# A change to a kernel

A Trainium2 kernel in raw Bass. Each change is traced through the code before it is run; then its result is given, and at the end why.

## The inputs

From the reference program:

~~~python
D_MODEL = 1024
BATCH = 1
SEQ = 256
DEPTH = 2
GRID_W = 64
CTX_LEN = 256
HEAD_DIM = 64
NORM_EPS = 1e-6
POOL_WIDTH = D_MODEL // 4
POOL_WINDOWS = (2, 4, 8, 16)
POOL_GROUP = POOL_WIDTH // 4
GLA_WIDTH = D_MODEL // 4
GLA_DK = 64
GLA_DV = 64
GLA_HEADS = GLA_WIDTH // GLA_DV
GLA_GATE_RANK = 16
GLA_GATE_NORM = 16.0
GLA_CHUNK = 64
ATTN_WIDTH = D_MODEL // 2
ATTN_Q_HEADS = ATTN_WIDTH // HEAD_DIM
ATTN_KV_HEADS = ATTN_Q_HEADS // 4
ATTN_KV_WIDTH = ATTN_KV_HEADS * HEAD_DIM
Q_BLOCK = 128
ROPE_THETA = 10000.0
MLP_HIDDEN = 4 * D_MODEL
IN_SIZES = (POOL_WIDTH,
            GLA_HEADS * GLA_DK, GLA_HEADS * GLA_DK,
            GLA_WIDTH, GLA_WIDTH,
            GLA_GATE_RANK, GLA_GATE_RANK,
            ATTN_WIDTH, ATTN_KV_WIDTH, ATTN_KV_WIDTH)
IN_WIDTH = sum(IN_SIZES)
MIX_WIDTH = POOL_WIDTH + GLA_WIDTH + ATTN_WIDTH
FOX_HEADS = 4
FOX_HEAD_DIM = 64
MOBA_HEADS = 4
MOBA_HEAD_DIM = 64
MOBA_BLOCK = 256
MOBA_TOPK = 3
MOBA_Q_CHUNK = 32
MLA_HEADS = 8
def setup_inputs(seed=0):
    out = dict(first_inputs(seed))
    for name, value in second_inputs(seed + 1).items():
        if name != "x":
            out[name + "_2"] = value
    return out
def setup_inputs(seed=0):
    import zlib
    import numpy as np
    out = dict(_drawn_inputs(seed))
    spreads = {}
    factors = {'g_mix': 3.351,
     's_pool': 3.046,
     'b_gate': 8.0,
     'g_gla': 8.0,
     'g_q': 8.0,
     'g_k': 8.0,
     'g_q_lat_2': 4.394}
    for name, (base, spread) in spreads.items():
        noise = np.random.default_rng([zlib.crc32(name.encode()), seed]).standard_normal(out[name].shape)
        drawn = base * np.exp(spread * noise) if base else spread * noise
        out[name] = __import__('jax').numpy.asarray(drawn.astype(out[name].dtype))
    for name, factor in factors.items():
        out[name] = (out[name] * factor).astype(out[name].dtype)
    return out
~~~

## The kernel

This version passes the check below. Parts that the changes do not touch are left out, as marked.

~~~python
import math
import numpy as np
import concourse.bass as bass
from concourse import mybir
from contextlib import ExitStack
D = 1024
P = 128
KT = D // P
L = 2
S = 256
TS = S // P
MODC = 512
# ... lines 13 to 37 left out
    at, out = 0, {}
# ... lines 39 to 47 left out
    at = sum(BATCHES[:b])
# ... lines 49 to 58 left out
    def take(m):
        got = mods[:m]
        del mods[:m]
        return got
# ... lines 63 to 81 left out
    at, out = [0] * NSLOT, {}
# ... lines 83 to 88 left out
def in1_jobs(l):
    out = []
    for c, (c0, c1) in enumerate(CH1):
        for t in range(4):
# ... lines 93 to 95 left out
            out.append((c, t, lo, hi, "s" if (l, len(out)) == (1, 1) else "va"[len(out) % 2]))
# ... lines 97 to 104 left out
def pairs1(l):
    return [(2 * s + q, hp, 256 * s) for s in range(2 if l < L - 1 else 1) for q in range(TS) for hp in range(4)]
# ... lines 107 to 122 left out
STEPS2 = [(kind, part[0], part[1]) for kind in ("fox", "moba")
# ... lines 124 to 127 left out
SCALE2 = {"fox": 1.0, "moba": 0.125, "mla": 96.0 ** -0.5}
# ... lines 129 to 134 left out
def trunks(nc, a, out):
# ... lines 136 to 139 left out
    X_AXIS = mybir.AxisListType.X
    ctx = ExitStack()
    with ctx:
# ... lines 143 to 150 left out
        actT_r = nc.alloc_sbuf_tensor_at("actT_r", [P, KT, 512], f32r, offset=base)
        ring_r = nc.alloc_sbuf_tensor_at("ring_r", [P, NSLOT, SLOT], f32r, offset=base + 4 * KT * 512)
        arena_r = nc.alloc_sbuf_tensor_at("arena_r", [P, ARENA], f32r, offset=base + 4 * (KT * 512 + NSLOT * SLOT))
        X = sb("X", [P, 4, D])
        params = sb("params", [P, 3972])
# ... lines 156 to 171 left out
        sqq = params[:, 3008:3520].rearrange("p (a n) -> p a n", a=2)
        sqk = params[:, 3520:3648]
        rot = [params[:, 3648 + 160 * i:3808 + 160 * i].rearrange("p (h f) -> p h f", f=16) for i in range(2)]
# ... lines 175 to 189 left out
        def carve(start, *shape, buf=arena):
            n = int(np.prod(shape))
            v = buf[:, start:start + n]
            assert start + n <= ARENA, (start, shape)
            if len(shape) == 2:
                v = v.rearrange("p (a b) -> p a b", a=shape[0])
            elif len(shape) == 3:
                v = v.rearrange("p (a b c) -> p a b c", a=shape[0], b=shape[1])
            return v
        xn = carve(0, 4, D)
        u = carve(0, 4, AV)
        V1 = carve(4 * AV, 4, P)
        M = carve(8320, KT, 512)
        mT = carve(8320 + 6 * 512, 2, 512)
        gate1 = t5
        bT = zspare[:, :].rearrange("p (j n) -> p j n", j=4)
        def mixer_views(l):
            own = SPLITS.index(("out1", l, 1)) % 2
            at, rest_at = WHI + SLOT * own, WHI + SLOT * (1 - own)
            qi = [carve(rest_at + 3072, 4, P), carve(at + 2560, 4, P)]
            return (carve(at, 4, 2, P), carve(at + 1024, 4, 2, P), carve(rest_at, 4, 512), carve(at + 2048, 4, P), qi,
                    carve(rest_at, 4, 512), carve(rest_at + 2048, 4, 256), carve(rest_at + 3584, 4, 32),
                    carve(rest_at + 3712, 16), carve(rest_at + 3728, 2, P))
        VIEWS1 = [mixer_views(l) for l in range(L)]
        def features(t):
            at, by = (AQ, 256) if t % 2 == 0 else (GK, 512)
            rows = u[:, :, at:at + 2 * by].rearrange("p f (d x) -> p f d x", d=2)[:, :, :, 0:256]
            return rows[:, 0:2], *[rows[:, f].rearrange("p d (h n) -> p d h n", h=2) for f in range(4)]
# ... lines 218 to 220 left out
        hid_hi = carve(0, 4, KT, P, buf=arena_r)
        hid_lo, hid_lo_r = carve(4096, 4, KT, P), carve(4096, 4, KT, P, buf=arena_r)
        act_lo, act_lo_r = carve(8320, KT, 512), carve(8320, KT, 512, buf=arena_r)
        act2_lo, act2_lo_r = actT[:, :, S:2 * S], actT_r[:, :, S:2 * S]
        tmpx = params[:, 0:1024].rearrange("p (a n) -> p a n", a=2)
        y2 = params[:, 0:2048].rearrange("p (t n) -> p t n", t=2)
        lat = carve(0, 2, LAT)
        cqT = carve(840, 2, S)
# ... lines 229 to 235 stand in the diff
        qfT = carve(5136, 4, S)
        kfT = carve(6160, 4, S)
        SP = carve(7184, 2, 512)
        ql = carve(8208, 2, 768)
        kc = carve(9744, 2, 768)
# ... lines 241 to 248 stand in the diff
        ggcol = cols[:, 92:108].rearrange("p (l k) -> p l k", l=2)
        diag2 = params[:, 2560:3328].rearrange("p (a n) -> p a n", a=6)
        sq2a = actT[:, 5, :]
        small2 = params[:, PAR2_SMALL_AT:PAR2_SMALL_AT + 388]
        mix_hi2 = [carve(8208, 4, S, buf=arena_r), carve(0, 4, S, buf=arena_r)]
        mix_lo2 = [carve(9232, 4, S, buf=arena_r), carve(1024, 4, S, buf=arena_r)]
        hid2_hi = carve(0, 22, S, buf=arena_r)
        hid2_lo, hid2_lo_r = carve(5632, 22, S), carve(5632, 22, S, buf=arena_r)
        sg2 = params[:, 2048:2560].rearrange("p (a n) -> p a n", a=2)
        junk2 = params[:, 2560:3072]
        bank = [ctx.enter_context(nc.psum_tensor(f"bank{i}", [P, 512], f32)) for i in range(5)]
        twin = ctx.enter_context(nc.psum_tensor("twin", [P, 2, 512], f32))
# ... lines 261 to 263 left out
        names = """cons_in slot_read par_in ga_in m_filled t5_stored t5_in out_stored
            v_filled v_emptied a_filled a_emptied s_filled s_emptied g_filled g_emptied v_step a_step
# ... lines 266 to 269 left out
        (cons_in, slot_read, par_in, ga_in, m_filled, t5_stored, t5_in, out_stored,
         v_filled, v_emptied, a_filled, a_emptied, s_filled, s_emptied, g_filled, g_emptied, v_step, a_step,
# ... lines 272 to 306 left out
        def par(at, name):
            s, n = at[name]
            return params[:, s:s + n]
        def par1(name):
            return par(p1at, name)
        def par2(name):
            s, n = p2at[name]
            s += PAR2_SMALL_AT - PAR2_BIG if s >= PAR2_BIG else 0
            return params[:, s:s + n]
# ... lines 316 to 335 left out
        gf = params[:, 1024:2048]
        mark = {}
# ... lines 338 to 340 left out
        def updates(kind, l):
            if kind == "par1":
                return sum(2 * len(tiles1(i)) for i in range(l))
            return updates("par1", L) + TS + 2 * TS * l
        block = ctx.enter_context(nc.Block())
        @block.sync
        def _(sp):
# ... lines 348 to 350 left out
            for key in LOADS:
                kind, l, c = key
                if kind == "par1":
                    if l > 0:
                        sp.wait_ge(x_ready, updates(kind, l))
                    sp.dma_start(params[:, 0:p1n], a["par1"][l]).then_inc(par_in, 16)
# ... lines 357 to 361 left out
                if kind == "par2b":
# ... lines 363 to 365 left out
                    sp.dma_start(params[:, 0:PAR2_BIG], a["par2"][l, :, 0:PAR2_BIG]).then_inc(par_in, 16)
# ... lines 367 to 408 left out
            for t in range(TS):
                sp.wait_ge(x_ready, updates("par2", L) - TS + 1 + t)
                sp.dma_start(out[0, t * P:(t + 1) * P, :], X[:, t, :]).then_inc(out_stored, 16)
            sp.wait_ge(out_stored, 16 * TS)
        @block.tensor
        def _(pe):
# ... lines 415 to 419 left out
            def take(r):
                banks, filled, emptied = rings[r]
                if k[r] >= len(banks):
                    pe.wait_ge(emptied, k[r] - len(banks) + 1)
                k[r] += 1
                return banks[(k[r] - 1) % len(banks)], filled
# ... lines 426 to 443 left out
            def through():
                k["unread"] += k["open"]
                k["open"] = 0
            def weights(key):
                through()
                pe.wait_ge(w_ready, SPLITS.index(key) + 1)
                k["open"] = 1
                return upper(key), lower(key)
# ... lines 452 to 455 left out
            def linear(out_, lhs, rhs, inc, order=range(KT), mixed=False, between=None):
                for i in order:
                    if between and i in INSIDE:
                        between(i)
                    if mixed:
                        pe.wait_ge(act_ready, nth(act_ready))
                    if k["turned"]:
                        who = actp_ready if i % 2 else act_ready
                        pe.wait_ge(who, nth(who))
                        k["turned"] -= 1
                    three(out_, lhs(i), rhs(i), i == order[0], i == order[-1], inc if i == order[-1] else None)
# ... lines 467 to 510 left out
                turn(tiles, "va", lambda ft, t: normal(n)[:, t, ft * P:(ft + 1) * P])
                k["turned"] = KT
            def done(r, n):
                pe.wait_ge(rings[r][2], n)
# ... lines 515 to 681 left out
            def mixer1(l):
# ... lines 683 to 687 left out
                done("s", k["s"])
                done("g", k["g"])
                at1["p"] = k["p"]
                done("a", mark["qT", l, 1])
                done("v", mark["qT", l, 3])
# ... lines 693 to 722 left out
                done("p", k["p"])
            def layer1(l):
# ... lines 725 to 729 left out
                for j, (c, t, lo, hi, r) in enumerate(in1_jobs(l)):
                    if l > 0 and j == 2:
                        normed([2, 3], 2 * l)
                    if c != last_c:
                        last_c, w = c, weights(("in1", l, c))
                    b, filled = take(r)
                    linear(b[:, 0:hi - lo], lambda i: [x[:, i, t * P:(t + 1) * P] for x in (actT_r, act_lo_r)],
# ... lines 737 to 741 left out
                through()
# ... lines 743 to 745 left out
                for half in range(2):
                    w = weights(("out1", l, half))
                    for t in tiles1(l):
                        b, filled = take("v")
                        linear(b[:, :], lambda i: [x[:, i, t * P:(t + 1) * P] for x in (actT_r, act_lo_r)],
# ... lines 751 to 755 left out
                if l == 0:
                    k["turned"] = KT
                    w = weights(("up1", 0, 0))
                    open_ = [take("s") for _ in range(2)]
                    def one_half(m, s, inc):
                        c = slice(S * s, S * s + S)
                        linear(open_[m][0][:, c], lambda i: [x[:, i, m * P:(m + 1) * P] for x in w],
                               lambda i: [x[:, i, c] for x in (actT_r, act_lo_r)], inc)
# ... lines 764 to 769 left out
                for q in range(4):
                    for c in (2 * q, 2 * q + 1):
                        if (l, c) != (0, 0):
                            w = weights(("up1", l, c))
                        for m in range(4):
# ... lines 775 to 779 left out
                            b, filled = take("va"[m % 2])
                            linear(b[:, 0:n], lambda i: [x[:, i, m * P:(m + 1) * P] for x in w],
                                   lambda i: [x[:, i, 0:n] for x in (actT_r, act_lo_r)], filled)
# ... lines 783 to 786 left out
                    for half in range(2):
                        w = weights(("down1", l, 2 * q + half))
# ... lines 789 to 799 left out
                through()
            def layer2(l):
                normed([0, 1], 2 * (L + l))
                def project(c, t):
                    c0, c1 = CH2[c]
                    if t == 0:
                        mark["w2"] = weights(("in2", l, c))
                    w = mark["w2"]
                    b, filled = take("va"[t])
                    linear(b[:, 0:c1 - c0], lambda i: [x[:, i, t * P:(t + 1) * P] for x in (actT_r, act2_lo_r)],
                           lambda i: [x[:, i, :] for x in w], filled)
                    mark["in2", l, c, t] = k["va"[t]]
                    if t == TS - 1:
                        through()
                def turned_heads(src, tok, rows, hp, r):
                    b, filled = take(r)
                    for e in range(2):
                        for t in range(TS):
                            tr(b[0:rows, S * e + t * P:S * e + (t + 1) * P], src(t, 2 * hp + e),
                               filled if e == 1 and t == 1 else None)
                    mark[tok, l, r, hp] = k[r]
                def scores(j):
                    kind, hs, q = STEPS2[j]
                    n = P * (q + 1)
                    for hp in sorted({h // 2 for h in hs}):
                        for r in "va":
                            done(r, mark[kind, l, r, hp])
                    b, filled = take("s")
                    for e, h in enumerate(hs):
# ... lines 829 to 835 stand in the diff
                def weights_turned(j):
                    pe.wait_ge(p2_ready, nth(p2_ready))
                    b, filled = take("a")
                    for c in range(4):
                        tr(b[:, c * P:(c + 1) * P], SP[:, j % 2, c * P:(c + 1) * P], filled if c == 3 else None)
                    mark["PT2", l, j] = k["a"]
                def values(j):
                    kind, hs, q = STEPS2[j]
                    done("a", mark["PT2", l, j])
                    b, filled = take("v")
                    for e, h in enumerate(hs):
                        v_ = vv[:, :, h, :] if kind == "mla" else vfm[:, :, h + 4 * (kind == "moba"), :]
# ... lines 848 to 850 left out
                def pair_turned(pr):
                    b, filled = take("v")
                    for i in range(2):
                        ft = 2 * pr + i
                        for t in range(TS):
# ... lines 856 to 864 left out
                for c in range(2):
                    for t in range(TS):
                        project(c, t)
# ... lines 868 to 874 left out
                for i in range(2):
                    for t in range(TS):
                        tr(b[:, S * i + t * P:S * i + (t + 1) * P], lat[:, t, CQ + i * P:CQ + (i + 1) * P],
                           filled if i == 1 and t == 1 else None)
                b, filled = take("v")
# ... lines 880 to 887 stand in the diff
                    for src, r in ((qa, "v"), (ka, "a")):
                        turned_heads(lambda t, h: src[:, 4 * t + h, :], "fox", 66, hp, r)
                pe.wait_ge(par_in, nth(par_in, 16))
                done("v", mark["lat", l])
                wq = par2("w_uq").rearrange("p (k n) -> p k n", k=2)
                wkv = par2("w_ukv")
                for t in range(TS):
# ... lines 895 to 897 left out
                                 lambda i: wq[:, i, 384 * n:384 * (n + 1)], filled, 2)
                    for n in range(2):
                        b, filled = take("a")
                        mm(b[:, :], ckvT[:, t * P:(t + 1) * P], wkv[:, 512 * n:512 * (n + 1)], inc=filled)
                mark["kv", l] = k["a"]
# ... lines 903 to 913 stand in the diff
                weights_turned(1)
                scores(2)
                scores(3)
                project(3, 1)
                done("v", mark["in2", l, 3, 0])
                done("a", mark["in2", l, 3, 1])
                for j in range(AHEAD, len(STEPS2) + AHEAD):
# ... lines 921 to 926 left out
                    if j == AHEAD:
                        pe.wait_ge(heads_ready, nth(heads_ready))
                        done("a", mark["kv", l])
                    if j in (AHEAD, AHEAD + 1):
                        for hp in (2 * (j - AHEAD), 2 * (j - AHEAD) + 1):
                            for src, r in ((ql, "v"), (kc, "a")):
                                turned_heads(lambda t, h: src[:, t, 96 * h:96 * h + 96], "mla", 96, hp, r)
# ... lines 934 to 947 left out
                done("v", mark["mix2", l, 2])
                w = weights(("out2", l, 0))
                banks = [take("v") for t in range(TS)]
# ... lines 951 to 958 left out
                done("a", mark["mix2", l, 3])
# ... lines 960 to 963 left out
                w = weights(("out2", l, 1))
                for t in range(TS):
                    b, filled = take("v")
                    linear(b[:, :], mixed(t), lambda i: [x[:, i, :] for x in w], filled)
                mark["y", l, 1] = k["v"]
                normed([0, 1], 2 * (L + l) + 1)
                for c in range(F2 // 256):
                    w = weights(("up2", l, c))
                    for m in range(2):
                        b, filled = take("s")
                        for g in range(2):
                            linear(b[:, S * g:S * (g + 1)],
                                   lambda i: [x[:, i, S * g + m * P:S * g + (m + 1) * P] for x in w],
                                   lambda i: [x[:, i, 0:S] for x in (actT_r, act2_lo_r)], filled if g == 1 else None)
                for half in range(2):
                    banks = [take("v") for t in range(TS)]
                    mark["y", l, 2 + half] = k["v"]
                    for c, (k0, k1) in enumerate(HC2):
                        w = weights(("down2", l, 3 * half + c))
# ... lines 983 to 990 left out
                through()
# ... lines 992 to 1008 left out
        def _(dve):
# ... lines 1010 to 1012 left out
            def step(ins, signal=v_step):
                ins.then_inc(signal, 1)
                dve.wait_ge(signal, nth(signal))
            def filled(r="v"):
                banks, s = {"v": (VB, v_filled), "s": (SB, s_filled), "g": (GB, g_filled)}[r]
                n = nth(s)
                dve.wait_ge(s, n)
                return banks[(n - 1) % len(banks)]
            def emptied(ins, r="v"):
                ins.then_inc(v_emptied if r == "v" else s_emptied, 1)
# ... lines 1023 to 1036 left out
            def mod_columns(b):
# ... lines 1038 to 1042 left out
                for vec in range(2):
                    step(tt(modc[:, b % 2, 0:n, :, vec], src[:, 0:n, :, vec], of, ALU.add),
                         v_emptied if vec == 1 else v_step)
# ... lines 1046 to 1059 left out
            def norm_tile(t, n):
                dve.wait_ge(sq_ready, nth(sq_ready))
                rstd([(t, 1, D)])
                step(v.tensor_scalar(normal(n)[:, t, :], X[:, t, :], rs[:, t:t + 1], None, ALU.mult), xn_ready)
# ... lines 1064 to 1142 left out
            def beside_in1(l, j):
# ... lines 1144 to 1160 left out
                if t in tiles1(l):
                    dve.wait_ge(a_emptied, mark["job", l, j - 1][1])
# ... lines 1163 to 1173 left out
            def heads(l):
# ... lines 1175 to 1181 left out
                dve.wait_ge(a_emptied, mark["qT", l, 1])
            def decays(l, tiles):
                ke4 = VIEWS1[l][2]
                for t in tiles:
                    dve.wait_ge(a_emptied, mark["dec", l, t])
# ... lines 1187 to 1205 left out
            def differences(l, t):
                dve.wait_ge(a_emptied, mark["bT", l, t])
# ... lines 1208 to 1284 left out
            def mixer1(l):
# ... lines 1286 to 1292 left out
                for i in range(n + 1):
                    if i + 1 < n:
                        largest1(l, i + 1)
                    for t in tiles:
                        w = WEIGHTED1[l][t]
                        if i == w:
                            if t == 0:
                                dve.wait_ge(a_emptied, mark["gT", l])
# ... lines 1301 to 1354 left out
            def layer1(l):
# ... lines 1356 to 1359 left out
                for j, (c, t, lo, hi, r) in enumerate(in1_jobs(l)):
# ... lines 1361 to 1368 left out
                    if r == "v":
# ... lines 1370 to 1374 left out
                        step(v.tensor_copy(u[:, t, c0 + lo:c0 + hi], b[:, 0:hi - lo]), v_emptied)
# ... lines 1376 to 1404 left out
                tiles = slice(0, len(tiles1(l)))
                for q in range(4):
                    for c in (2 * q, 2 * q + 1):
                        if l > 0:
                            split(after(("up1", l, c)))
                        for m in range(4):
# ... lines 1411 to 1414 left out
                            if m % 2 == 0 and (l, c, m) != (0, 0, 0):
                                b = filled()
                                step(v.tensor_scalar(low, b[:, 0:n].rearrange("p (t n) -> p t n", n=P), 0.0, None,
                                                     ALU.max), v_emptied)
# ... lines 1419 to 1446 left out
            def final_sum(t):
                dve.wait_ge(rstd_ready, nth(rstd_ready))
                step(v.scalar_tensor_tensor(out=X[:, t, :], in0=X[:, t, :], scalar=rs[:, t:t + 1], in1=gf,
                                            op0=ALU.mult, op1=ALU.mult), x_ready)
            def scaled(t, n):
                dve.wait_ge(rstd_ready, nth(rstd_ready))
                step(v.tensor_scalar(normal(n)[:, t, :], X[:, t, :], rs[:, t:t + 1], None, ALU.mult), xn_ready)
            def last_norms():
                c = slice(MODC, D)
                for t in range(TS):
                    b = filled()
                    step(tt(tmpx[:, t, :], b[:, :], GA[:, t // 2, c], ALU.mult), v_emptied)
                    step(tt(X[:, t, c], X[:, t, c], tmpx[:, t, :], ALU.add), x_ready)
# ... lines 1460 to 1472 left out
            def residual2(keys, behind):
                dve.wait_ge(ga_in, nth(ga_in, 32))
                for half in range(2):
                    c = slice(half * MODC, (half + 1) * MODC)
# ... lines 1477 to 1481 left out
                    for t in range(TS):
# ... lines 1483 to 1491 left out
                        step(tt(y2[:, t, c], b[:, :], GA[:, 0, c], ALU.mult), v_emptied)
                        if half == 1:
                            dve.wait_ge(rstd_ready, nth(rstd_ready))
                            step(v.scalar_tensor_tensor(out=X[:, t, :], in0=y2[:, t, :], scalar=rs[:, t:t + 1],
                                                        in1=X[:, t, :], op0=ALU.mult, op1=ALU.add), x_ready)
                for t in range(TS):
                    behind(t)
            def layer2(l):
                turned([0, 1], act2_lo, act2_lo_r)
# ... lines 1501 to 1503 left out
                step(v.tensor_copy(lat[:, 0, :], b[:, 0:LAT]), v_emptied)
                dve.wait_ge(a_emptied, mark["in2", l, 0, 1])
# ... lines 1506 to 1509 left out
                for t in range(TS):
# ... lines 1511 to 1516 left out
                for t in range(TS):
                    for i, (c0, c1, g) in enumerate(((CQ, CKV, "g_q_lat"), (CKV, KR, "g_kv_lat"))):
                        x = lat[:, t, c0:c1]
                        step(v.scalar_tensor_tensor(out=x, in0=x, scalar=rs[:, 2 * i + t:2 * i + t + 1],
                                                    in1=par2(g), op0=ALU.mult, op1=ALU.mult),
                             lat_ready if t == 1 and i == 1 else v_step)
                split(after(("in2", l, 1)))
                dve.wait_ge(flog_ready, nth(flog_ready))
                step(tt(lf[:, :, :], lf[:, :, :], lft[:, :, :], ALU.subtract), lf_ready)
                b = filled()
                step(v.tensor_scalar(qa[:, 0:4, 0:64], b[:, 0:256].rearrange("p (h c) -> p h c", h=4), 0.125, None,
                                     ALU.mult))
                step(v.tensor_copy(ka[:, 0:4, 0:64], b[:, 256:512].rearrange("p (h c) -> p h c", h=4)), v_emptied)
                step(v.memset(qa[:, :, 64:65], 1.0))
                step(v.memset(ka[:, :, 65:66], 1.0))
                b = filled("g")
                step(v.tensor_scalar(ka[:, :, 64:65], bc(b[:, 0:8], 2, 1), -1.0, None, ALU.mult))
                step(v.tensor_copy(qa[:, :, 65:66], bc(b[:, 0:8], 2, 1)), g_emptied)
                step(v.memset(vfm[:, :, :, 64:65], 1.0))
                step(v.memset(vv[:, :, :, 64:65], 1.0), qa_ready)
                b = filled()
                step(v.tensor_copy(cqT[:, :, :], b[:, :].rearrange("p (k n) -> p k n", k=2)), v_emptied)
# ... lines 1539 to 1546 stand in the diff
                                       b[0:rows, :].rearrange("p (h n) -> p h n", h=2)), v_emptied)
                table = const("rope2").rearrange("p (t c f) -> p t c f", t=2, c=2)
                t1 = lat[:, 0, 0:128].rearrange("p (h f) -> p h f", f=16)
                t2 = lat[:, 0, 128:256].rearrange("p (h f) -> p h f", f=16)
                def positions(t):
# ... lines 1552 to 1558 left out
                    step(v.tensor_copy(k8[:, :, 64:96], bc(kr, 1, 8)), heads_ready if t == 1 else v_step)
                def largest(j):
# ... lines 1561 to 1563 left out
                    if q == 0:
                        mask = t5[:, :, P:S] if kind == "moba" else bc(const("causal")[:, P:S], 1, 4)
# ... lines 1566 to 1568 left out
                    else:
                        for e, h in enumerate(hs):
                            mask = t5[:, h, :] if kind == "moba" else const("causal")
                            step(v.tensor_tensor_reduce(out=SP[:, j % 2, S * e:S * e + S], in0=b[:, S * e:S * e + S],
                                                        in1=mask, scale=1.0, scalar=-3.0e38, op0=ALU.add, op1=ALU.max,
                                                        accum_out=mx[:, at + e:at + e + 1]),
                                 s_emptied if e == 1 else v_step)
                    step(v.tensor_scalar(nm[:, at:at + len(hs)], mx[:, at:at + len(hs)], -SCALE2[kind], None, ALU.mult),
                         nm_ready)
                def weighted_sums(j):
                    kind, hs, q = STEPS2[j]
                    n = len(hs)
                    c0 = {"fox": 0, "moba": 256, "mla": 512}[kind] + 64 * hs[0]
# ... lines 1582 to 1585 left out
                    step(tt(o, x[:, :, 0:64], bc(rinv[:, 0:n], 2, 64), ALU.mult), v_emptied)
                def group_scales(at, n):
                    dve.wait_ge(rstd_ready, nth(rstd_ready))
                    for i in range(at, at + n):
                        step(v.tensor_scalar(diag2[:, i, :], ident, rs[:, i:i + 1], None, ALU.mult),
                             mixt_ready if i == at + n - 1 else v_step)
# ... lines 1592 to 1600 left out
                def rest_latents(t, b, signal):
                    dve.wait_ge(mixh_ready, nth(mixh_ready))
                    for i in range(4):
                        ins = rest2(4 + i, slice(t * P, (t + 1) * P), b[:, i * P:(i + 1) * P])
# ... lines 1605 to 1608 left out
                for hp in range(2):
                    turned_heads(qfT, 66, hp)
                for t in range(TS):
                    for n in range(2):
                        b = filled()
                        step(v.tensor_copy(ql[:, t, 384 * n:384 * n + 384], b[:, 0:384]), v_emptied)
# ... lines 1615 to 1622 stand in the diff
                    step(tt(t5[:, :, :], t5[:, :, :], bc(const("causal"), 1, 4), ALU.add))
                dve.wait_ge(a_emptied, mark["kv", l])
                positions(1)
                b = filled()
                step(v.tensor_copy(vfm[:, 0, :, 0:64], b[:, :].rearrange("p (h c) -> p h c", c=64)), v_emptied)
                largest(2)
                largest(3)
                for j in range(AHEAD, len(STEPS2) + AHEAD):
# ... lines 1631 to 1633 left out
                    if j in (AHEAD, AHEAD + 1):
                        for hp in (2 * (j - AHEAD), 2 * (j - AHEAD) + 1):
                            turned_heads(qcT, 96, hp)
# ... lines 1637 to 1648 left out
                    if j == 13:
                        group_scales(4, 1)
                        for pr in range(2):
                            b = filled()
                            dve.wait_ge(mixh_ready, nth(mixh_ready))
                            for i in range(2):
                                step(rest2(2 * pr + i, slice(0, S), b[:, S * i:S * i + S]),
                                     v_emptied if i == 1 else v_step)
                    if j == 14:
                        rest_latents(0, filled(), v_emptied)
                        nth(v_emptied)
# ... lines 1660 to 1663 left out
                rest_latents(1, AB[(mark["mix2", l, 3] - 1) % 2], a_emptied)
                residual2([[("out2", l, 0)], [("out2", l, 1)]], lambda t: norm_tile(t, 2 * (L + l) + 1))
                turned([0, 1], act2_lo, act2_lo_r)
# ... lines 1667 to 1693 left out
            for h in range(4):
                b = filled()
                step(v.tensor_scalar(t5rows[:, h, :], b[:, :], 8.0, None, ALU.mult), v_emptied)
# ... lines 1697 to 1704 left out
        def _(act):
            nth = counter()
            at1 = {}
            def step(ins, signal=a_step):
                ins.then_inc(signal, 1)
                act.wait_ge(signal, nth(signal))
            def filled(r="a"):
                banks, s = (AB, a_filled) if r == "a" else (SB, s_filled)
                n = nth(s)
                act.wait_ge(s, n)
                return banks[(n - 1) % len(banks)]
            def f(o, x, func, **kw):
                return nc.scalar.activation(o, x, func, **kw)
            def sums(b):
                act.wait_ge(m_filled, MODS.index(batch(b)[-1]) + 1)
                step(f(part_sums[:, b % 2, :], MB[:, :], ACT.Copy), sums_ready)
# ... lines 1721 to 1730 left out
            def squared(tiles, n):
                for t in tiles:
                    for _ in range(2 if n == 2 * L else 1):
                        if n:
                            act.wait_ge(x_ready, nth(x_ready))
                        step(f(normal(n)[:, t, :], X[:, t, :], ACT.Square, accum_out=ss[:, t:t + 1]), sq_ready)
                if n % 2:
                    gate_loads(n)
            def squares2(l, stage, half):
                n = mark["y", l, 2 * stage + half] - TS
                for t in range(TS):
# ... lines 1742 to 1744 left out
            def normed_half(s):
                c = slice(S * s, S * s + S)
                for ft in range(1, KT, 2):
                    b = filled()
                    step(f(act_lo[:, ft, c], b[:, 0:S], ACT.Identity, scale=modT[:, 1, ft, s:s + 1],
                           bias=modT[:, 0, ft, s:s + 1]), a_emptied)
                    step(f(actT_r[:, ft, c], act_lo[:, ft, c], ACT.Copy), acth_ready)
            def normed_halves(n):
                for t in range(4):
                    act.wait_ge(x_ready, nth(x_ready))
                    step(f(normal(n)[:, t, :], X[:, t, :], ACT.Square, accum_out=ss[:, t:t + 1]), sq_ready)
# ... lines 1756 to 1763 left out
            def normed(tiles, n):
# ... lines 1765 to 1769 left out
                for ft in range(1, KT, 2):
                    b = filled()
                    for s in range(len(tiles) // 2):
                        last = s == len(tiles) // 2 - 1
                        step(f(lo[:, ft, S * s:S * s + S], b[:, S * s:S * s + S], ACT.Identity,
                               scale=modT[:, 1, ft, s:s + 1], bias=modT[:, 0, ft, s:s + 1]),
                             a_emptied if last else a_step)
# ... lines 1777 to 1789 left out
            def mixed_high(l, ks):
                n = P * len(tiles1(l))
                for i in ks:
                    if i < 2:
                        act.wait_ge(v_emptied, mark["pool", l])
                    elif i >= 4:
                        act.wait_ge(v_emptied, mark["pv", l, len(pairs1(l)) - 8 + i])
# ... lines 1797 to 1822 left out
            def gated_heads(l):
                n = P * len(tiles1(l))
                for dst, scale in ((VIEWS1[l][0], 0.125), (VIEWS1[l][1], 1.0)):
                    for hp in range(2):
                        b = filled()
                        step(f(dst[:, 0:n // P, hp, :], b[:, 0:n].rearrange("p (t n) -> p t n", n=P), ACT.Copy, scale=scale),
                             a_emptied)
            def logs(l, t):
                b = filled()
                step(f(bT[:, :, :], b[:, :].rearrange("p (j n) -> p j n", j=4), ACT.Copy), a_emptied)
# ... lines 1833 to 1839 left out
            def main_scores(l, t):
                AT = VIEWS1[l][3]
                for pr in range(2):
                    n = mark["AT", l, t] - 1 + pr
                    act.wait_ge(v_filled, n)
                    step(f(AT[:, 2 * pr:2 * pr + 2, :], VB[(n - 1) % 2][:, 0:256].rearrange("p (h i) -> p h i", h=2),
                           ACT.Copy), main_ready)
# ... lines 1847 to 1849 left out
            def pooling(l):
                n = P * len(tiles1(l))
                for g in range(2):
                    b = filled()
                    step(f(mT[:, g, 0:n], b[:, 0:n], ACT.Copy), a_emptied)
            def gated_turned(l, t):
                b = filled()
                step(f(M[:, 2:4, t * P:(t + 1) * P], b[:, 0:256].rearrange("p (k n) -> p k n", k=2), ACT.Copy),
                     a_emptied)
# ... lines 1859 to 1866 left out
            def turned1(l, i):
# ... lines 1868 to 1870 left out
                step(f(VIEWS1[l][5][:, i % 4, :], b[:, :], ACT.Copy), a_emptied)
            def spread(l, p):
                n = mark["pv", l, p]
                act.wait_ge(v_filled, n)
                step(f(VIEWS1[l][9][:, p % 2, :], VB[(n - 1) % 2][:, P:2 * P], ACT.Copy), spread_ready)
# ... lines 1876 to 1918 left out
            def layer1(l):
# ... lines 1920 to 1925 left out
                def projected(c, t, lo, hi, r):
                    b = filled(r)
                    c0 = CH1[c][0]
                    if c == 0:
                        step(f(V1[:, t, :], b[:, AV - c0:hi], ACT.Copy))
                        hi = AV - c0
                    step(f(u[:, t, c0 + lo:c0 + hi], b[:, 0:hi - lo], ACT.Copy), a_emptied if r == "a" else s_emptied)
# ... lines 1933 to 1957 left out
                tiles = slice(0, len(tiles1(l)))
                for q in range(4):
                    for c in (2 * q, 2 * q + 1):
                        split(after(("up1", l, c)))
                        for m in (1, 3) if (l, c) != (0, 0) else (0, 1, 3):
# ... lines 1963 to 1966 left out
                            step(f(low, b[:, 0:n].rearrange("p (t n) -> p t n", n=P), ACT.Relu),
                                 a_emptied if r == "a" else s_emptied)
                            step(f(low, low, ACT.Square))
                            step(f(hid_hi[:, tiles, i, :], low, ACT.Copy), hsq_ready)
                    for half in range(2):
                        split(after(("down1", l, 2 * q + half)))
            def layer2(l):
# ... lines 1974 to 1977 left out
                step(f(lat[:, 1, :], b[:, 0:LAT], ACT.Copy), a_emptied)
                split(after(("in2", l, 1)))
                act.wait_ge(fneg_ready, nth(fneg_ready))
                softplus(lft[:, :, :], flog_ready)
                b = filled()
# ... lines 1983 to 1990 stand in the diff
                           ACT.Copy), a_emptied)
                def exponents2(j):
                    kind, hs, q = STEPS2[j]
                    n, at = P * (q + 1), 4 * (j % 2)
                    act.wait_ge(nm_ready, nth(nm_ready))
# ... lines 1996 to 1999 left out
                def weights_turned(j):
                    b = filled()
                    step(f(PT2[j % 2], b[:, :], ACT.Copy), a_emptied)
                def high_latents(t, b):
                    for i in range(4):
                        step(f(mix_hi2[1][:, i, t * P:(t + 1) * P], b[:, i * P:(i + 1) * P], ACT.Copy,
                               scale=ggcol[:, l, 4 + i:5 + i]), mixh_ready if i == 3 else a_step)
                for hp in range(2):
                    turned_heads(kfT, 66, hp)
                for t in range(TS):
                    for n in range(2):
                        b = filled()
                        kv = b[:, :].rearrange("p (h e c) -> p h e c", h=4, e=2)
                        k8 = kc[:, t, :].rearrange("p (h c) -> p h c", h=8)
                        step(f(k8[:, 4 * n:4 * n + 4, 0:64], kv[:, :, 0, :], ACT.Copy))
# ... lines 2015 to 2022 stand in the diff
                exponents2(2)
                b = filled()
                step(f(vfm[:, 1, :, 0:64], b[:, :].rearrange("p (h c) -> p h c", c=64), ACT.Copy), a_emptied)
                exponents2(3)
                for j in range(AHEAD, len(STEPS2) + AHEAD):
# ... lines 2028 to 2031 left out
                    if j in (AHEAD, AHEAD + 1):
                        for hp in (2 * (j - AHEAD), 2 * (j - AHEAD) + 1):
                            turned_heads(kcT, 96, hp)
                    if j in (8, 9):
                        split_part(("out2", l, 0), j - 8)
                    if j == 9:
                        act.wait_ge(v_emptied, mark["pv2", l, 5])
# ... lines 2039 to 2042 left out
                    if j == 11:
                        act.wait_ge(v_emptied, mark["pv2", l, 7])
                        step(f(sq2a, mix2[:, 0, 512:1024], ACT.Square, accum_out=ss[:, 4:5]), gsq_ready)
                        sums(L + l + 1)
                    if j == 13:
                        for pr in range(2):
                            n = mark["mix2", l, pr]
                            act.wait_ge(v_filled, n)
                            for i in range(2):
                                step(f(mix_hi2[0][:, 2 * pr + i, :], VB[(n - 1) % 2][:, S * i:S * i + S], ACT.Copy,
# ... lines 2053 to 2063 left out
                nth(a_emptied)
# ... lines 2065 to 2078 left out
            act.dma_start(X[:, 0:2, :], a["x"][0].rearrange("(t p) d -> p t d", p=P)).then_inc(x_in, 16)
            act.dma_start(X[:, 2:4, :], a["ctx"][0].rearrange("(t p) d -> p t d", p=P)).then_inc(x_in, 16)
# ... lines 2081 to 2089 left out
        def _(pool):
# ... lines 2091 to 2094 left out
            for kind, *what in handed:
# ... lines 2096 to 2100 left out
                elif kind == "t5":
                    pool.wait_ge(v_emptied, 4)
# ... lines 2103 to 2117 left out
def constants():
# ... lines 2119 to 2135 left out
    out["rope1"] = r1.reshape(TS, P, 64).transpose(1, 0, 2).reshape(P, 128)
# ... lines 2137 to 2139 left out
    out["rope2"] = r2.reshape(TS, P, 32).transpose(1, 0, 2).reshape(P, 64)
# ... lines 2141 to 2151 left out
    band = band.reshape(4, TS, P, S).transpose(2, 1, 0, 3).reshape(P, 2048)
# ... lines 2153 to 2161 left out
    at, n = offsets(CONST)[0]["bias"]
# ... lines 2163 to 2206 left out
~~~

## The check

Each version is built for the chip and then run in the instruction-level simulator with its race detector on. The run must end, and the outputs must be finite and agree with the reference within bounds. A version can fail by a data race, a semaphore race, a deadlock, NaN or inf, wrong values, a read of memory that it has not written, or a refusal by the build. The simulator fills memory that was never written with NaN and refuses most reads of bytes that still belong to an earlier tile.

## Change 1, to the kernel above

~~~diff
--- before.py
+++ after.py
@@ -229,7 +229,6 @@
         ckvT = carve(1352, S)
         qa = carve(1608, 8, 66)
         ka = carve(2136, 8, 66)
-        qkm = carve(2664, 2, 512)
         qcT = carve(0, 8, S)
         kcT = carve(2048, 8, S)
         vfm = carve(4096, 2, 8, 65)
@@ -241,8 +240,7 @@
         vv = carve(11280, 2, 8, 65)
         lf = carve(12320, 2, 4)
         lft = carve(12328, 2, 4)
-        qmT = params[0:64, 0:1024].rearrange("p (h n) -> p h n", h=4)
-        kmT = params[0:64, 1024:2048].rearrange("p (h n) -> p h n", h=4)
+        qkmT = X[:, 2, :].rearrange("p (m n) -> p m n", m=4)
         PT2 = [zspare[:, :], params[:, 2048:2560]]
         mix2 = actT[:, 0:4, :].rearrange("p (t a) n -> p t (a n)", t=2)
         sq2 = actT[:, 4, :]
@@ -829,7 +827,8 @@
                         if kind == "fox":
                             lhs, rhs = qfT[0:66, h, q * P:(q + 1) * P], kfT[0:66, h, 0:n]
                         elif kind == "moba":
-                            lhs, rhs = qmT[:, h, q * P:(q + 1) * P], kmT[:, h, 0:n]
+                            rows = slice(64 * (h % 2), 64 * (h % 2) + 64)
+                            lhs, rhs = qkmT[rows, h // 2, q * P:(q + 1) * P], qkmT[rows, 2 + h // 2, 0:n]
                         else:
                             lhs, rhs = qcT[0:96, h, q * P:(q + 1) * P], kcT[0:96, h, 0:n]
                         mm(b[:, n * e:n * e + n], lhs, rhs, inc=filled if h == hs[-1] else None)
@@ -880,8 +879,14 @@
                 for t in range(TS):
                     tr(b[:, t * P:(t + 1) * P], lat[:, t, CKV:KR], filled if t == 1 else None)
                 mark["lat", l] = k["v"]
-                for t in range(TS):
-                    project(2, t)
+                w = weights(("in2", l, 2))
+                for m in range(4):
+                    b, filled = take("va"[m % 2])
+                    linear(b[:, 0:S], lambda i: [x[:, i, m * P:(m + 1) * P] for x in w],
+                           lambda i: [x[:, i, 0:S] for x in (actT_r, act2_lo_r)], filled)
+                    for hp in range(2):
+                        mark["moba", l, "va"[m % 2], hp] = k["va"[m % 2]]
+                through()
                 pe.wait_ge(qa_ready, nth(qa_ready))
                 done("a", mark["in2", l, 1, 1])
                 for hp in range(2):
@@ -903,11 +908,6 @@
                 scores(0)
                 scores(1)
                 fill()
-                done("v", mark["in2", l, 2, 0])
-                done("a", mark["in2", l, 2, 1])
-                for hp in range(2):
-                    for at, r in ((0, "v"), (256, "a")):
-                        turned_heads(lambda t, h: qkm[:, t, at + 64 * h:at + 64 * h + 64], "moba", 64, hp, r)
                 fill()
                 project(3, 0)
                 weights_turned(0)
@@ -1539,8 +1539,9 @@
                 b = filled()
                 step(v.tensor_copy(ckvT, b[:, 0:S]), v_emptied)
                 split(after(("in2", l, 2)))
-                b = filled()
-                step(v.tensor_copy(qkm[:, 0, :], b[:, :]), v_emptied)
+                for m in (0, 2):
+                    b = filled()
+                    step(v.tensor_copy(qkmT[:, m, :], b[:, 0:S]), v_emptied)
                 def turned_heads(dst, rows, hp):
                     b = filled()
                     step(v.tensor_copy(dst[0:rows, 2 * hp:2 * hp + 2, :],
@@ -1615,8 +1616,6 @@
                     if t == 0:
                         positions(0)
                 largest(0)
-                for hp in range(2):
-                    turned_heads(qmT, 64, hp)
                 largest(1)
                 if l == 0:
                     dve.wait_ge(t5_in, 16)
@@ -1983,8 +1982,9 @@
                 step(f(qa[:, 4:8, 0:64], b[:, 0:256].rearrange("p (h c) -> p h c", h=4), ACT.Copy, scale=0.125))
                 step(f(ka[:, 4:8, 0:64], b[:, 256:512].rearrange("p (h c) -> p h c", h=4), ACT.Copy), a_emptied)
                 split(after(("in2", l, 2)))
-                b = filled()
-                step(f(qkm[:, 1, :], b[:, :], ACT.Copy), a_emptied)
+                for m in (1, 3):
+                    b = filled()
+                    step(f(qkmT[:, m, :], b[:, 0:S], ACT.Copy), a_emptied)
                 def turned_heads(dst, rows, hp):
                     b = filled()
                     step(f(dst[0:rows, 2 * hp:2 * hp + 2, :], b[0:rows, :].rearrange("p (h n) -> p h n", h=2),
@@ -2015,8 +2015,6 @@
                         step(f(vv[:, t, 4 * n:4 * n + 4, 0:64], kv[:, :, 1, :], ACT.Copy), a_emptied)
                 exponents2(0)
                 gate_loads(2 * (L + l))
-                for hp in range(2):
-                    turned_heads(kmT, 64, hp)
                 exponents2(1)
                 weights_turned(0)
                 weights_turned(1)
~~~

### Trace

1. The hunks in order.
 - Views: `qkm` (arena 2664, 1024 floats) goes.
 - Views: `qmT` and `kmT` (params, rows 0 to 63) go. `qkmT = X[:, 2, :]` comes, as 4 blocks of 256 on 128 partitions.
 - PE `scores`: moba operands become `qkmT[rows, h // 2, ...]` and `qkmT[rows, 2 + h // 2, 0:n]`, with `rows` at 64*(h % 2).
 - PE: `project(2, t)` becomes four weight-stationary products into "v", "a", "v", "a", with `mark["moba", ...]` set there.
 - PE: two `done` calls and four moba `turned_heads` go.
 - DVE: one `qkm` copy becomes two copies to blocks 0 and 2; two `turned_heads(qmT, ...)` go.
 - ACT: the same for blocks 1 and 3; `turned_heads(kmT, ...)` goes.

2. Does the new product put the right columns in the right blocks? `lhs = w[:, i, m*P:(m+1)*P]`, `rhs = actT_r/act2_lo_r[:, i, 0:S]`, output 128 x 256. The output partitions are the 128 weight columns. m=0 is q heads 0 and 1, m=1 q heads 2 and 3, m=2 k heads 0 and 1, m=3 k heads 2 and 3. The old code read q at `64 * h` and k at `256 + 64 * h`, so the column order agrees. Head 3 reads partitions 64 to 127 of blocks 1 and 3, which is correct. The form is the one `up2` uses, with 256 fp32 columns, half a bank.

3. Do fill and drain counts match? PE takes "v" twice and "a" twice; earlier it was 1 projection plus 2 turns on each. DVE calls `filled()` for m 0 and 2, ACT for m 1 and 3, each with its own `emptied` step. The removed turns go from both sides, two each. The order on "v" is cqT, ckvT, m0, m2, then the fox turns; DVE drains in that order. On "a" it is `in2 1,1`, m1, m3, then fox; ACT agrees. The counts balance.

4. Can the splits deadlock? DVE and ACT run `split(after(("in2", l, 2)))` before draining m0 and m1. The two-bank "v" ring lets m0 use the bank of cqT and m2 the bank of ckvT, both emptied before that split. On "a", m3 needs the bank of `in2 1,1` emptied, which ACT does before its split. PE therefore finishes all four and reaches `through()` without needing a drain behind a split. This closes.

5. Are the marks sufficient? Both `hp` keys are written on every trip, so the final values are the m=2 count on "v" and the m=3 count on "a". `scores` runs `done(r, mark[kind, l, r, hp])` for both r, so `v_emptied` covers blocks 0 and 2, and `a_emptied` blocks 1 and 3. The score reads follow the writes. `project(3, ...)` assigns its own `mark["w2"]` at t == 0, so bypassing `project(2, ...)` leaves no stale weights there.

6. Who else uses `X[:, 2, :]` then? The context rows are loaded by `act.dma_start(X[:, 2:4, :], ...)`. In layer 1 with l=1, `normed([2, 3], 2 * l)` transposes their normalised copies, which were made from them earlier. Layer 2 names tiles `[0, 1]` in `normed`, `turned` and `residual2` over TS=2, and the output DMA stores tiles 0 and 1. The earlier reads precede transposes whose results lead to these projections: DVE and ACT only write after a PE fill that follows them. For l=1 the l=0 score reads precede later PE fills. The bytes are free, and the write covers all 128 partitions and all 1024 columns, so nothing unwritten is read.

7. Do the removed waits and regions matter? `params` 0:2048 is now written less, and arena 2664 also less, so these removals add no access. The removed `done` pair guarded `qkm`, which no longer exists.

8. Are the new score operands legal? `lhs` and `rhs` both start at partition 0 or both at 64, K=64, which the Trainium skill's TensorE page allows as row tile starts. They are SBUF fp32.

9. Which PSUM bytes do these matmuls write, and from which row tiles? `b, filled = take("s")` gives one bank per step. The loop `for e, h in enumerate(hs)` writes `b[:, n * e:n * e + n]`, all 128 partitions. At q=0, n=128, and the mask `t5[:, :, P:S]`, to which `bc(const("causal"), 1, 4)` is added, shows four heads: h=0 to columns 0:128 from rows 0 to 63, h=1 to 128:256 from rows 64 to 127, h=2 to 256:384 from rows 0 to 63, h=3 to 384:512 from rows 64 to 127. All lie in one 2 KiB bank, in all four quadrants.

10. Does something order these? Only the last carries `inc=filled`; no wait stands between h=0 and h=1. Formerly each head's operands started at partition 0 with K=64, so the heads shared row groups and ran one behind another. The Trainium skill's PSUM page says different row tiles may not access one bank at the same time, that software must synchronise them, and that such writes, of one tiling mode into one bank and quadrant, raise a collision at four or more fp32 columns per matmul. Its TensorE page says matmuls in distinct row groups run concurrently, starting about 4 ns apart. Issue order on PE is thus no separation here. Disjoint columns do not help, since the conflict is per bank and quadrant.

11. Could other steps avoid it? At q=1 the mask loop takes heads `hs` at `S * e`, two per step; `c0 + 64 * hs[0]` implies adjacent heads, so one even and one odd, again rows 0 and 64 in one bank. The definition of `part` is left out, but the four-head step at q=0 is enough. Fox (66 rows) and mla (96 rows) start at partition 0 throughout, so they have no such pair.

12. Weighing: layout, counts, marks, slots and the reuse of `X[:, 2, :]` close. What remains is the pair of unsynchronised writes into one "s" bank from row tiles 0 and 64, met at the first moba score step on every schedule. The values would be right if the simulator ran matmuls one after another, so the uncertainty is whether the checker models row tiles. The forecast is a PSUM bank conflict, reported as a data race.

Verdict before the run: it fails with a data race (chance of passing: 33 in 100).

### Result

The version failed with a data race.

~~~text
PsumBankConflict: PSUM bank conflict (core 0): PE WRITE(twin) and the earlier PE WRITE(twin) both use PSUM bank 5, partitions 0-31, and nothing orders them: the earlier instruction is PE instruction #5674 and engine PE is only synchronized with PE instructions through #5623. PSUM collision: two Tensor Engine matmuls from different row tiles (stationary operands at SBUF partitions 0 and 64, tiling mode 64x128) write the same PSUM bank quadrant (partitions 0-127 and 0-127) without ordering. The PE array runs different row tiles of one tiling mode concurrently; on trn2 this is NRT error 1004 (PSUM_COLLISION) at 4 or more fp32 columns per matmul and silently wrong sums at 1-2 columns.
Prior Instruction I-6928 :  PE Matmult wait:S[s_emptied]>=25 out=[dt.float32@twin_set:[[1024, 128], [1, 128]]] in=[dt.float32@X_set+2560:[[4096, 64], [1, 128]], dt.float32@X_set+2048:[[4096, 64], [1, 128]]] start_tensor_calc=True stop_tensor_calc=True tile_size=(64, 128) tile_position=(0, 0) 
Current Instruction I-6929 :  PE Matmult out=[dt.float32@twin_set+128:[[1024, 128], [1, 128]]] in=[dt.float32@X_set+264704:[[4096, 64], [1, 128]], dt.float32@X_set+264192:[[4096, 64], [1, 128]]] start_tensor_calc=True stop_tensor_calc=True tile_size=(64, 128) tile_position=(64, 0) 
~~~

## Trying a fix

Steps 9 and 10 found this. I-6928 is head 0, rows 0 to 63 into twin columns 0:128; I-6929 is head 1, rows 64 to 127 into columns 128:256, in bank 5 with no wait. Each further head needs its predecessor's completion, in two-head steps too.

~~~diff
--- before.py
+++ after.py
@@ -260,5 +260,5 @@
         VB, AB, SB, MB, GB = bank[0:2], (bank[2], bank[4]), (twin[:, 0, :], twin[:, 1, :]), bank[3], [last_bank]
         PB = (twin[:, 0, :], twin[:, 1, :], last_bank)
-        names = """cons_in slot_read par_in ga_in m_filled t5_stored t5_in out_stored
+        names = """head_done cons_in slot_read par_in ga_in m_filled t5_stored t5_in out_stored
             v_filled v_emptied a_filled a_emptied s_filled s_emptied g_filled g_emptied v_step a_step
             gla_ready ms_ready rstd_ready pool_ready cexp_ready cT_ready sums_ready modT_ready
@@ -266,5 +266,5 @@
             ke_ready main_ready gexp_ready aq_ready nm_ready mixt_ready hid_ready hsq_ready whi_ready w_ready acth_ready act_ready actp_ready
             fneg_ready flog_ready lf_ready qa_ready lat_ready heads_ready p2_ready sg_ready mixh_ready late_in half_ready gsq_ready p_filled p_emptied rinv_ready high_ready spread_ready""".split()
-        (cons_in, slot_read, par_in, ga_in, m_filled, t5_stored, t5_in, out_stored,
+        (head_done, cons_in, slot_read, par_in, ga_in, m_filled, t5_stored, t5_in, out_stored,
          v_filled, v_emptied, a_filled, a_emptied, s_filled, s_emptied, g_filled, g_emptied, v_step, a_step,
          gla_ready, ms_ready, rstd_ready, pool_ready, cexp_ready, cT_ready, sums_ready, modT_ready,
@@ -832,5 +832,8 @@
                         else:
                             lhs, rhs = qcT[0:96, h, q * P:(q + 1) * P], kcT[0:96, h, 0:n]
-                        mm(b[:, n * e:n * e + n], lhs, rhs, inc=filled if h == hs[-1] else None)
+                        if kind == "moba" and e > 0:
+                            pe.wait_ge(head_done, nth(head_done))
+                        between_heads = head_done if kind == "moba" else None
+                        mm(b[:, n * e:n * e + n], lhs, rhs, inc=filled if h == hs[-1] else between_heads)
                 def weights_turned(j):
                     pe.wait_ge(p2_ready, nth(p2_ready))
~~~

Every moba matmul but a step's last now raises head_done, and PE waits for that count before the next head, so row tiles 0 and 64 never overlap in one bank. Each wait follows its own increment, hence no deadlock. The new name stands first in both lists; the left-out allocation likely pairs them by position. The helper mm likely adds one to inc. A later fault over X or the counts, so far hidden, remains possible. Chance of passing: 79 in 100.

The patched version passed the check.

The run bears out that one completion wait before each further moba head orders the row tiles; the patched version was not run on a chip. The patch cures the fault. If `hs` lists adjacent heads, as steps 9 and 11 infer without the left-out `part`, neighbouring heads of a step differ in row tile, and in this order no wait is spare. It gives up their overlap within a step and keeps the turn-free projection. How the left-out lines allocate `head_done` and how `mm` raises it were guesses, which the pass supports.

## Why change 1 failed

The deciding rule is in the Trainium skill's PSUM page: different row tiles may not access one bank at the same time, software must keep them apart, and disjoint columns do not help. Before the change, `qmT` and `kmT` kept every moba head on partitions 0 to 63, so one row tile served them all. A run on the chip would go wrong too: that page measured error 1004 at four or more fp32 columns per matmul.

The trace in hindsight. The forecast was right. Steps 9 and 10 decided it, and both hold for the pair that the message prints.

Step 9 took the four-head step from the mask's shape, and step 11 inferred adjacent heads, because `part` is left out; both were inferences. The message confirms two adjacent 128-column writes, not all four heads.

The result settles step 12's doubt whether the checker models row tiles. The patched version keeps scratch in `X[:, 2, :]`, which supports step 6 in the simulator only.

To carry over. When a change moves small-K matmul operands to another start partition, list the row tiles of all matmuls that write the same quadrant of one PSUM bank without a wait between them; disjoint columns do not separate different row tiles.
